# A change to a kernel

A Trainium2 kernel in Tile. Each change is traced through the code before it is run; then its result is given, and at the end why.

## The inputs

From the reference program:

~~~python
D_MODEL = 1024
BATCH = 1
SEQ = 512
DEPTH = 1
HEAD_DIM = 64
A_HEADS = 8
B_HEADS = 8
IDX_HEADS = 8
IDX_DIM = 64
DILATED_PATTERNS = ((128, 1), (512, 4), (2048, 16))
TOPK_MAX = 256
D_A = A_HEADS * HEAD_DIM
D_B = B_HEADS * HEAD_DIM
D_FF = ((8 * D_MODEL + 767) // 768) * 256
ROPE_THETA = 10000.0
RMS_EPS = 1e-6
BLOCK = 128
ATTN_SCALE = HEAD_DIM ** -0.5
IDX_SCALE = (IDX_DIM ** -0.5) * (IDX_HEADS ** -0.5)
IN_SPLITS = (D_A, D_A, D_A, D_B, HEAD_DIM, HEAD_DIM, IDX_HEADS * IDX_DIM, IDX_DIM, IDX_HEADS, D_MODEL, D_MODEL)
IN_OFFSETS = tuple(int(o) for o in np.cumsum(IN_SPLITS)[:-1])
D_IN = int(sum(IN_SPLITS))
kernel_name = 'hybrid_dilated_dsa_gated_block'
_drawn_inputs = setup_inputs
def setup_inputs(seed: int = 0) -> dict:
    key = jax.random.key(seed)
    ks = jax.random.split(key, 12)
    f32 = jnp.float32
    def dense(k, shape, fan_in):
        return jax.random.normal(k, shape, f32) * fan_in ** -0.5
    def gain(k, shape):
        return 1.0 + 0.02 * jax.random.normal(k, shape, f32)
    return {
        'x': jax.random.normal(ks[0], (BATCH, SEQ, D_MODEL), f32),
        'norm_mix': gain(ks[1], (DEPTH, D_MODEL)),
        'w_in': dense(ks[2], (DEPTH, D_MODEL, D_IN), D_MODEL),
        'w_up_a': dense(ks[3], (DEPTH, D_A, D_MODEL), D_A),
        'w_up_b': dense(ks[4], (DEPTH, D_B, D_MODEL), D_B),
        'w_out': dense(ks[5], (DEPTH, D_MODEL, D_MODEL), D_MODEL),
        'norm_ffn': gain(ks[6], (DEPTH, D_MODEL)),
        'w_gate': dense(ks[7], (DEPTH, D_MODEL, D_FF), D_MODEL),
        'w_up': dense(ks[8], (DEPTH, D_MODEL, D_FF), D_MODEL),
        'w_down': dense(ks[9], (DEPTH, D_FF, D_MODEL), D_FF),
        'norm_final': gain(ks[10], (D_MODEL,)),
    }
def setup_inputs(seed=0):
    import zlib
    import numpy as np
    out = dict(_drawn_inputs(seed))
    spreads = {}
    factors = {'norm_mix': 4.492, 'norm_ffn': 3.75, 'norm_final': 2.921}
    for name, (base, spread) in spreads.items():
        noise = np.random.default_rng([zlib.crc32(name.encode()), seed]).standard_normal(out[name].shape)
        drawn = base * np.exp(spread * noise) if base else spread * noise
        out[name] = __import__('jax').numpy.asarray(drawn.astype(out[name].dtype))
    for name, factor in factors.items():
        out[name] = (out[name] * factor).astype(out[name].dtype)
    return out
~~~

## The kernel

This version passes the check below.

~~~python
import math
from contextlib import ExitStack, contextmanager
import numpy as np
import concourse.bass as bass
import concourse.tile as tile
from concourse import mybir
from concourse._compat import with_exitstack
from concourse.masks import make_identity
F32 = mybir.dt.float32
F32R = mybir.dt.float32r
AF = mybir.ActivationFunctionType
ALU = mybir.AluOpType
P = 128
T = 512
D = 1024
KT = D // P
NB = T // P
HD = 64
NH = 8
DFF = 2816
NF = DFF // P
D_IN = 4808
TOPK = 128
EPS = 1e-6
NEG = -1.0e30
LOWEST = -3.0e38
ATTN_SCALE = HD ** -0.5
IDX_SCALE = (64 ** -0.5) * (8 ** -0.5)
QA, KA, VA, QB, KB, VB, QI, KI, WI, GA, GB = (
    0, 512, 1024, 1536, 2048, 2112, 2176, 2688, 2752, 2760, 3784)
@with_exitstack
def hybrid_block(ctx: ExitStack, tc: tile.TileContext, x, norm_mix, w_in, w_up_a, w_up_b, w_out,
                 norm_ffn, w_gate, w_up, w_down, norm_final, c_rope, c_ropeT, c_mask, out):
    nc = tc.nc
    x2 = x.rearrange("b t d -> (b t) d")
    out2 = out.rearrange("b t d -> (b t) d")
    win, wua, wub, wo = w_in[0], w_up_a[0], w_up_b[0], w_out[0]
    wg, wu, wd = w_gate[0], w_up[0], w_down[0]
    const = ctx.enter_context(tc.tile_pool(name="const", bufs=1))
    kp = ctx.enter_context(tc.tile_pool(name="kp", bufs=1))
    small = ctx.enter_context(tc.tile_pool(name="small", bufs=4))
    at_stack = ExitStack()
    wp = ctx.enter_context(tc.tile_pool(name="wp", bufs=1))
    ap = at_stack.enter_context(tc.tile_pool(name="ap", bufs=1))
    levels = {}
    @contextmanager
    def level(n):
        saved = tc.cur_priority
        tc.cur_priority = levels.get(n, 1000000 * n)
        try:
            yield
        finally:
            levels[n] = tc.cur_priority
            tc.cur_priority = saved
    def k2(dt=F32, name="k2"):
        return kp.tile([P, 512], dt, tag="k2", bufs=K2, name=name)
    K2 = 39
    RAW, WB = 5, 8
    NFP = 12
    TKL = 4
    VAB = 3
    LOWB = 1
    PRE = 2
    DV = 0
    LEAD = 8
    GAT = (1, 2, 5)
    UPA = 4
    RES = 4
    NQB = 20
    SW1, SW2 = (0,), (1,)
    SQD = (0, 1)
    WPER = (1, 0, 1)
    NWARM = 12
    W2A = 4
    SPB2 = 2
    PH = (-1,)
    IA, IB, IC = 3, 3, 3
    W2B = 4
    GSX, GSQ = 1, nc.sync
    WB0 = 2
    GTF = 1
    NSB = 2
    SQ = {0: (), 1: (0, 1), 2: (2, 3)}
    GROUPS = ((0,), (1,), (2, 3))
    KLP = 1
    SPA = (3, 3, 2, 1)
    SPB = 3
    TK = (1, 1, 1)
    DVE_T = 99
    MARGIN = 3
    ET = mybir.EngineType
    MENG = {ET.PE, ET.DVE, ET.Activation, ET.Pool}
    RT1, RT2, RT3 = 1, 1, 1
    PLO = [(0, 1)]
    PLOA = (1, 0, 1, 1)
    YB = 4
    DOTF = 1.0
    ident = const.tile([P, P], F32, name="ident")
    make_identity(nc, ident)
    xs = []
    tc.cur_priority = 1000000
    def load_x(b):
        halves = []
        for h in range(2):
            t = k2(name=f"x_{b}_{h}")
            nc.sync.dma_start(t, x2[b * P:(b + 1) * P, h * 512:(h + 1) * 512])
            halves.append(t)
        return halves
    WMAX = 512
    cnt = [0]
    MAN = [False]
    class Chunk:
        def __init__(self, src, cols, kts=KT, per=2, pool_lo=None):
            self.cols, self.kts, self.per, self.pool_lo = cols, kts, per, pool_lo
            self.n = sum(c for _, c in cols)
            self.sv = src.rearrange("(k p) c -> p k c", p=P)
            self.res, self.pending, self.fetched = [], None, []
        def done(self):
            return len(self.res) == self.kts and self.pending is None
        def view(self, tile_):
            return tile_[:, :self.per * self.n].rearrange("p (a c) -> p a c", a=self.per)
        def fetch(self):
            k0 = len(self.res) + self.per * len(self.fetched)
            raw = self.view(wp.tile([P, WMAX], F32, tag="raw", bufs=RAW, name="raw"))
            o = 0
            for c0, cn in self.cols:
                nc.sync.dma_start(raw[:, :, o:o + cn], self.sv[:, k0:k0 + self.per, c0:c0 + cn])
                o += cn
            self.fetched.append(raw)
        def more(self):
            if self.pending:
                raw, hi, lo = self.pending
                cnt[0] += 1
                who = self.pool_lo or PLO[0]
                eng = nc.gpsimd if who[cnt[0] % len(who)] else nc.vector
                eng.tensor_tensor(lo, raw, hi.bitcast(F32), op=ALU.subtract)
                self.pending = None
                return
            if not self.fetched:
                self.fetch()
            raw = self.fetched.pop(0)
            hi = self.view(wp.tile([P, WMAX], F32R, tag="whi", bufs=WB, name="whi"))
            lo = self.view(wp.tile([P, WMAX], F32R, tag="wlo", bufs=WB, name="wlo"))
            nc.scalar.activation(hi, raw, AF.Copy)
            self.res += [(hi[:, j], lo[:, j]) for j in range(self.per)]
            self.pending = (raw, hi, lo)
        def __getitem__(self, k):
            while k >= len(self.res) or (self.pending and k >= len(self.res) - self.per):
                self.more()
            return self.res[k]
    def chunk(*args, **kw):
        c = Chunk(*args, **kw)
        while not c.done():
            c.more()
        return c
    coming = []
    def ahead():
        while coming and coming[0].done():
            coming.pop(0)
        if coming:
            coming[0].more()
    def stream(*args, **kw):
        c = Chunk(*args, **kw)
        return lambda: c
    def mm3(o, l, r, start, stop):
        nc.tensor.matmul(o, l[0], r[0], start=start, stop=False)
        nc.tensor.matmul(o, l[1], r[0], start=False, stop=False)
        nc.tensor.matmul(o, l[0], r[1], start=False, stop=stop)
    ps = ctx.enter_context(tc.tile_pool(name="ps", bufs=1, space=bass.MemoryType.PSUM))
    def acc(name="acc"):
        return ps.tile([P, 512], F32, tag="acc", bufs=3, name=name)
    def trp(name="tr"):
        return ps.tile([P, 512], F32, tag="tr", bufs=2, name=name)
    def sps(name="s"):
        return ps.tile([P, 512], F32, tag="s", bufs=3, name=name)
    gs = const.tile([16, P], F32, name="gs")
    start = ExitStack()
    start.enter_context(tc.manual_schedule())
    warm = const.tile([P, 1], F32, name="warm")
    nc.scalar.activation(warm, ident[:, 0:1], AF.Sqrt)
    if GSX:
        xs.append(load_x(0))
    GSQ.dma_start(gs[0:8, :], norm_mix.rearrange("o (k p) -> (o k) p", p=P))
    GSQ.dma_start(gs[8:16, :], norm_ffn.rearrange("o (k p) -> (o k) p", p=P))
    if not GSX:
        xs.append(load_x(0))
    W_I1 = Chunk(win, [(QI, 256)], pool_lo=SW1)
    W_I2 = Chunk(win, [(QI + 256, 328)], per=1, pool_lo=SW2)
    for i in range(4):
        W_I1.fetch()
    for b in range(1, NB):
        xs.append(load_x(b))
    W_I2.fetch()
    rope = k2(name="rope").rearrange("p (b s d) -> p b s d", b=NB, s=2)
    nc.sync.dma_start(rope, c_rope)
    ropeT = ap.tile([P, 2, 512], F32, name="ropeT")
    wt = acc("warm")
    for _ in range(NWARM):
        nc.tensor.transpose(wt[:, :P], ident, ident)
    gT = const.tile([P, 16], F32, name="gT")
    def turn_g():
        gp = acc("gp")
        nc.tensor.transpose(gp[:, :16], gs, ident[:16, :16])
        nc.vector.tensor_copy(gT, gp[:, :16])
    if GTF:
        turn_g()
    def rstd_of(v, n, name, r=None, scaled=False):
        q = [small.tile([P, n], F32, tag=f"rstd{i}", name=f"{name}_{i}") for i in range(3)]
        t = small.tile([P, n], F32, tag="rstd_t", name=f"{name}_t")
        nc.scalar.activation(q[0], v, AF.Sqrt)
        nc.vector.reciprocal(q[0], q[0])
        for i, three in ((0, 3.0), (1, 12.0)):
            if n == 1:
                nc.vector.scalar_tensor_tensor(t, q[i], v, q[i], op0=ALU.mult, op1=ALU.mult)
            else:
                nc.vector.tensor_tensor(t, q[i], q[i], op=ALU.mult)
                nc.vector.tensor_tensor(t, t, v, op=ALU.mult)
            nc.vector.scalar_tensor_tensor(q[i + 1], t, three, q[i], op0=ALU.subtract, op1=ALU.mult)
        if scaled:
            return q[2]
        r = const.tile([P, n], F32, name=f"{name}_r") if r is None else r
        nc.vector.tensor_scalar(r, q[2], 0.0625, None, op0=ALU.mult)
        return r
    def mean_sq(s0, s1, n, name):
        v = small.tile([P, n], F32, tag="rstd_v", name=f"{name}_v")
        nc.vector.tensor_scalar(v, s0, 1.0 / D, EPS, op0=ALU.mult, op1=ALU.add)
        nc.vector.scalar_tensor_tensor(v, s1, 1.0 / D, v, op0=ALU.mult, op1=ALU.add)
        return v
    def row_bcast(r, name, alloc, pool=None):
        p_ = alloc("rb")
        for b in range(NB):
            nc.tensor.transpose(p_[:, b * P:(b + 1) * P], r[:, b:b + 1].to_broadcast([P, P]), ident)
        t = pool.tile([P, 512], F32, name=name) if pool else k2(name=name)
        nc.vector.tensor_copy(t, p_)
        return t
    hT = [(k2(F32R, f"hTh{k}"), k2(F32R, f"hTl{k}")) for k in range(KT)]
    rs1 = const.tile([P, NB], F32, name="rs1")
    def turn_x(bs, kk):
        n = len(bs)
        p_ = [alloc("xT") for alloc in ((trp, sps) if kk else (sps, trp))]
        for j in range(4):
            for i, b in enumerate(bs):
                k = kk + j
                nc.tensor.transpose(p_[j % 2][:, (j // 2 * n + i) * P:(j // 2 * n + i + 1) * P],
                                    xs[b][k // 4][:, (k % 4) * P:(k % 4 + 1) * P], ident)
        return p_
    def split_x(p_, bs, kk):
        n = len(bs)
        c = slice(bs[0] * P, (bs[-1] + 1) * P)
        for j in range(4):
            k = kk + j
            hi, lo = hT[k]
            src = p_[j % 2][:, j // 2 * n * P:(j // 2 + 1) * n * P]
            nc.scalar.activation(hi[:, c], src, AF.Copy, scale=gT[:, k:k + 1])
            nc.vector.scalar_tensor_tensor(lo[:, c], src, gT[:, k:k + 1], hi[:, c].bitcast(F32), op0=ALU.mult, op1=ALU.subtract)
            yield
    ssh = const.tile([P, NB, 2], F32, name="ssh")
    def square_x(b):
        for h in range(2):
            jk = ap.tile([P, 512], F32, tag="sm", bufs=4, name="junk")
            if SQD[h]:
                nc.vector.scalar_tensor_tensor(jk, xs[b][h], 1.0, xs[b][h], op0=ALU.mult, op1=ALU.mult, accum_out=ssh[:, b, h:h + 1])
            else:
                nc.scalar.activation(jk, xs[b][h], AF.Square, accum_out=ssh[:, b, h:h + 1])
    queue, later = [], []
    debt = [0.0]
    def defer(n, fn):
        if MAN[0]:
            later.append([n, fn])
        else:
            fn()
    def settle(n=1):
        for _ in range(n):
            for e in later:
                e[0] -= 1
            while any(e[0] <= 0 for e in later):
                i = next(i for i, e in enumerate(later) if e[0] <= 0)
                later.pop(i)[1]()
    def run_part():
        cost, part = queue.pop(0)
        part()
        settle()
        if MAN[0]:
            ahead()
        topk_some(TK[2])
        debt[0] -= cost
    def fill(us):
        debt[0] += us
        with level(3):
            while queue and debt[0] > 0:
                run_part()
        if not queue:
            debt[0] = min(debt[0], 0.0)
    def drain(until=0):
        with level(3):
            while len(queue) > until:
                run_part()
            if not queue:
                settle(9)
        debt[0] = 0.0
    def proj_parts(get_w, n, b, done, alloc=None):
        p_ = []
        def part(k0):
            if k0 == 0:
                p_.append((alloc or acc)("proj"))
            W = get_w()
            for k in range(k0, k0 + 4):
                hi, lo = hT[k]
                mm3(p_[0][:, :n], (hi[:, b * P:(b + 1) * P], lo[:, b * P:(b + 1) * P]), W[k], k == 0, k == KT - 1)
            if k0 + 4 == KT:
                done(p_[0])
        return [(12 * n / 2400, lambda k0=k0: part(k0)) for k0 in (0, 4)]
    def lazily(make):
        got = []
        def get():
            if not got:
                got.append(make())
            return got[0]
        return get
    def rope_to(z, src, nh, b):
        r = rs1[:, b:b + 1]
        s3 = src.rearrange("p (h d) -> p h d", d=HD)
        if nh <= 4:
            t1 = k2(name="t1")
            t1, t2 = t1[:, :nh * HD], t1[:, 256:256 + nh * HD]
        else:
            t1, t2 = k2(name="t1")[:, :nh * HD], k2(name="t2")[:, :nh * HD]
        t13 = t1.rearrange("p (h d) -> p h d", d=HD)
        t23 = t2.rearrange("p (h d) -> p h d", d=HD)
        C = rope[:, b, 0, :].unsqueeze(1).to_broadcast([P, nh, HD])
        Sn = rope[:, b, 1, 0:32].unsqueeze(1).to_broadcast([P, nh, 32])
        Sp = rope[:, b, 1, 32:64].unsqueeze(1).to_broadcast([P, nh, 32])
        nc.vector.scalar_tensor_tensor(t13, s3, r, C, op0=ALU.mult, op1=ALU.mult)
        nc.vector.scalar_tensor_tensor(t23[:, :, 0:32], s3[:, :, 32:64], r, Sn, op0=ALU.mult, op1=ALU.mult)
        nc.vector.scalar_tensor_tensor(t23[:, :, 32:64], s3[:, :, 0:32], r, Sp, op0=ALU.mult, op1=ALU.mult)
        nc.gpsimd.tensor_tensor(z, t1, t2, op=ALU.add)
    HALF = [slice(0, 64), slice(64, 128)]
    HALF = [slice(0, 64), slice(64, 128)]
    def queries(z, name):
        q = [k2(F32R, f"{name}{h}") for h in range(2)]
        for h, r in enumerate(HALF):
            nc.scalar.activation(q[h][r, :], z[r, :], AF.Copy)
        def low():
            for h, r in enumerate(HALF):
                nc.vector.tensor_tensor(q[h][HALF[1 - h], :], z[r, :], q[h][r, :].bitcast(F32), op=ALU.subtract)
        defer(1, low)
        return q
    def key_pair(z, name):
        hi, lo = k2(F32R, name + "h"), k2(F32R, name + "l")
        nc.scalar.activation(hi, z, AF.Copy)
        nc.vector.tensor_tensor(lo, z, hi.bitcast(F32), op=ALU.subtract)
        return (hi, hi), lo
    def keys(z, name):
        hi, lo = [k2(F32R, f"{name}{h}") for h in range(2)], k2(F32R, name + "l")
        for h, r in enumerate(HALF):
            nc.scalar.activation(hi[h][r, :], z[r, :], AF.Copy)
            nc.scalar.activation(hi[h][HALF[1 - h], :], z[r, :], AF.Copy)
        def low():
            for h, r in enumerate(HALF):
                (nc.gpsimd if KLP else nc.vector).tensor_tensor(lo[r, :], z[r, :], hi[h][r, :].bitcast(F32), op=ALU.subtract)
        defer(1, low)
        return hi, lo
    def key_twice(z, name):
        hi, lo = k2(F32R, name + "h"), k2(F32R, name + "l")
        r = HALF[0]
        for o in HALF:
            nc.scalar.activation(hi[o, :], z[r, :], AF.Copy)
        def low():
            for o in HALF:
                nc.vector.tensor_tensor(lo[o, :], z[r, :], hi[r, :].bitcast(F32), op=ALU.subtract)
        defer(1, low)
        return (hi, hi), lo
    def heads_T(zs, slot, name):
        p_ = acc(name)
        for b in range(NB):
            nc.tensor.transpose(p_[:, b * P:(b + 1) * P], zs[b][:, slot * P:(slot + 1) * P], ident)
        return p_
    def slot_parts(get_w, m, done):
        p_ = []
        def part(k0):
            if k0 == 0:
                p_.append(acc("slot"))
            W = get_w()
            for k in range(k0, k0 + 2):
                mm3(p_[0], (W[k][0][:, m * P:(m + 1) * P], W[k][1][:, m * P:(m + 1) * P]), hT[k], k == 0, k == KT - 1)
            if k0 + 2 == KT:
                done(p_[0])
        return [(6 * 512 / 2400, lambda k0=k0: part(k0)) for k0 in range(0, KT, 2)]
    def rope_T(p_, rows, then):
        raw, sw, z = kp.tile([P, 512], F32, tag="rp", bufs=2, name="raw"), k2(name="sw"), k2(name="z")
        nc.scalar.activation(raw, p_, AF.Copy)
        for i in range(rows // 32):
            o = 32 * (i ^ 1)
            nc.sync.dma_start(sw[32 * i:32 * i + 32, :], raw[o:o + 32, :])
        r = slice(0, rows)
        def straight():
            (nc.vector if RT1 else nc.gpsimd).tensor_tensor(z[r, :], raw[r, :], ropeT[r, 0, :], op=ALU.mult)
        def crossed():
            (nc.vector if RT2 else nc.gpsimd).tensor_tensor(sw[r, :], sw[r, :], ropeT[r, 1, :], op=ALU.mult)
            (nc.vector if RT3 else nc.gpsimd).tensor_tensor(z[r, :], z[r, :], sw[r, :], op=ALU.add)
            defer(1, lambda: then(z))
        defer(1, straight)
        defer(3, crossed)
        return raw
    def idx_parts(res, tiles):
        zs = lazily(lambda: [k2(name=f"z1_{b}") for b in range(2)] + [k2(name=f"z2_{b}") for b in range(NB)])
        z1 = lambda b: zs()[b // 2][:, (b % 2) * 256:(b % 2 + 1) * 256]
        z2 = lambda b: zs()[2 + b][:, :384]
        def done1(p_, b):
            rope_to(z1(b), p_[:, :256], 4, b)
        def done2(p_, b):
            rope_to(z2(b)[:, :320], p_[:, :320], 5, b)
            nc.gpsimd.tensor_copy(z2(b)[:, 320:384], z2(b)[:, 256:320])
            nc.vector.tensor_scalar(tiles[:, b, :], p_[:, 320:328], rs1[:, b:b + 1], IDX_SCALE, op0=ALU.mult, op1=ALU.mult)
        first = [proj_parts(lambda: W_I1, 256, b, lambda p_, b=b: roped.append(lambda: done1(p_, b)), sps if b >= SPB2 else None) for b in range(NB)]
        second = [proj_parts(lambda: W_I2, 328, b, lambda p_, b=b: done2(p_, b)) for b in range(NB)]
        def turn(i, z, slot):
            return [(0.43, lambda: res.__setitem__(i, (queries if i else key_pair)(heads_T([z(b) for b in range(NB)], slot, f"idx{i}"), f"idx{i}")))]
        return (first, second, [turn(1, z1, 0), turn(2, z1, 1)], [turn(0, z2, 2), turn(3, z2, 0), turn(4, z2, 1)])
    def mqa_parts(res):
        ws = [stream(win, [(QB + 256 * c, 256)]) for c in range(2)] + [stream(win, [(KB, 128)], per=4)]
        def done_q(i, p_):
            rope_T(p_, P, lambda z: res.__setitem__(1 + i, queries(z, f"qB{i}")))
        def done_kv(p_):
            kv.append(rope_T(p_, HD, lambda z: res.__setitem__(0, key_twice(z, "kB"))))
        def turn_v():
            t_ = acc("vT")
            for b in range(NB):
                nc.tensor.transpose(t_[:, b * HD:(b + 1) * HD], kv[0][HALF[1], b * P:(b + 1) * P], ident[HALF[1], HALF[1]])
            v = vb()
            for b in range(NB):
                src = t_[:, b * HD:(b + 1) * HD]
                nc.scalar.activation(v[:, b, 0:64], src, AF.Copy, scale=rs1[:, b:b + 1])
                nc.vector.scalar_tensor_tensor(v[:, b, 64:128], src, rs1[:, b:b + 1],
                                               v[:, b, 0:64].bitcast(F32), op0=ALU.mult, op1=ALU.subtract)
        kv = []
        return ([slot_parts(ws[2], 0, done_kv)] +
                [slot_parts(ws[i // 2], i % 2, lambda p_, i=i: done_q(i, p_)) for i in range(4)], [(0.43, turn_v)], ws)
    va = {}
    def va_parts(c):
        get_w = stream(win, [(VA + 256 * c, 256)])
        def done(p_, b):
            for pr in (2 * c, 2 * c + 1):
                if b == 0:
                    va[pr] = ap.tile([P, NB, 2, P], F32R, tag="va", bufs=VAB, name=f"va{pr}")
                src = p_[:, pr % 2 * P:(pr % 2 + 1) * P].rearrange("p (s d) -> p s d", s=2)
                vh, vl = va[pr][:, b, :, 0:64], va[pr][:, b, :, 64:128]
                nc.scalar.activation(vh, src, AF.Copy, scale=rs1[:, b:b + 1])
                defer(1, lambda vl=vl, src=src, vh=vh: nc.vector.scalar_tensor_tensor(
                    vl, src, rs1[:, b:b + 1], vh.bitcast(F32), op0=ALU.mult, op1=ALU.subtract))
        return [proj_parts(get_w, 256, b, lambda p_, b=b: done(p_, b)) for b in range(NB)], get_w
    qkA = {}
    def qka_parts(pr):
        get_w = stream(win, [(QA + P * pr, P), (KA + P * pr, P)])
        qkA[pr] = {}
        def done(m, p_):
            rope_T(p_, P, lambda z: qkA[pr].__setitem__(m, (keys if m else queries)(z, f"qk{m}A{pr}")))
        return [slot_parts(get_w, m, lambda p_, m=m: done(m, p_)) for m in range(2)], get_w
    def gate_parts(base, c, store):
        get_w = stream(win, [(base + c * 256, 256)])
        def part(m, k0, p_):
            if k0 == 0:
                p_.append(acc("gate"))
            W = get_w()
            for k in range(k0, k0 + 2):
                l = (W[k][0][:, m * P:(m + 1) * P], W[k][1][:, m * P:(m + 1) * P])
                mm3(p_[0], l, hT[k], k == 0, k == KT - 1)
            if k0 + 2 == KT:
                t = k2(name="gate")
                nc.vector.tensor_tensor(t, p_[0], rb1[0], op=ALU.mult)
                defer(1, lambda: nc.scalar.activation(t, t, AF.Tanh, scale=0.5))
                store.append(t)
        res = []
        for m in range(2):
            p_ = []
            res.append([(6 * 512 / 2400, lambda m=m, k0=k0, p_=p_: part(m, k0, p_)) for k0 in range(0, KT, 2)])
        return res, get_w
    def flat(*lists):
        return [x for l in lists for x in l]
    def qk(o, q, k, half, b, w):
        r = HALF[half]
        qs = slice(b * P, (b + 1) * P)
        return [(o[:, :w], q[half][:, qs], k[0][half][:, :w]), (o[:, :w], q[half][r, qs], k[1][r, :w])]
    def qk_units(units, name):
        tiles = [sps(name) for _ in units]
        mms = [qk(t, q, k, half, b, (b + 1) * P) for t, (q, k, half, b) in zip(tiles, units)]
        for i in range(2):
            for m in mms:
                nc.tensor.matmul(*m[i], start=i == 0, stop=i == 1)
        return tiles
    zero = const.tile([P, P], F32, name="zero")
    nc.gpsimd.memset(zero, 0.0)
    maskb = {0: const.tile([P, P], F32, name="maskb0")}
    nc.gpsimd.affine_select(out=maskb[0], in_=zero, compare_op=ALU.is_ge, fill=NEG, base=0,
                            pattern=[[-1, P]], channel_multiplier=1)
    top, cur = {}, {}
    def topk_ops():
        for r in range(TOPK // 8):
            for b in (3, 2, 1):
                src = score[b] if r == 0 else cur[b]
                yield nc.vector.max(top[b][:, 8 * r:8 * r + 8], src[:, :(b + 1) * P])
            if r < TOPK // 8 - 1:
                for b in (3, 2, 1):
                    w = (b + 1) * P
                    src = score[b] if r == 0 else cur[b]
                    yield nc.vector.match_replace(cur[b][:, :w], top[b][:, 8 * r:8 * r + 8], src[:, :w], LOWEST)
        for b in (3, 2, 1):
            w = (b + 1) * P
            thr = top[b][:, TOPK - 1:TOPK]
            need = small.tile([P, 1], F32, name="need")
            e0 = ap.tile([P, TOPK], F32, tag="e0", bufs=1, name="e0")
            yield nc.vector.tensor_scalar(e0, top[b], thr, None, op0=ALU.is_equal, op1=ALU.add, accum_out=need)
            eq = ap.tile([P, 512], F32, tag="eq", bufs=1, name="eq")[:, :w]
            yield nc.vector.tensor_scalar(eq, score[b][:, :w], thr, None, op0=ALU.is_equal)
            cs = cur[b][:, :w]
            yield nc.vector.tensor_tensor_scan(cs, eq, eq, 0.0, op0=ALU.add, op1=ALU.bypass)
            yield nc.vector.scalar_tensor_tensor(eq, cs, need, eq, op0=ALU.is_le, op1=ALU.mult)
            yield nc.vector.scalar_tensor_tensor(eq, score[b][:, :w], thr, eq, op0=ALU.is_gt, op1=ALU.add)
            yield nc.vector.tensor_scalar(score[b][:, :w], eq, 1.0, -NEG, op0=ALU.subtract, op1=ALU.mult)
            maskb[b] = score[b]
    topk = []
    def topk_some(n):
        with level(TKL):
            for _ in range(n):
                if topk and next(topk[0], None) is None:
                    topk.clear()
    PTW = 3 * 384 + 512
    def pt_view(t, j0, n, c0, c):
        v = bass.AP(tensor=t.tensor, offset=t.offset + j0 * 384 + c0, ap=[t.ap[0], [384, n], [1, c]])
        return v
    class Head:
        def __init__(self, q, k, half, mask, v, store):
            self.q, self.k, self.half, self.mask, self.v, self.store = q, k, half, mask, v, store
            self.ph = self.pl = None
        def softmax(self, p_, b):
            w = (b + 1) * P
            sm = ap.tile([P, 512], F32, tag="sm", bufs=4, name="sm")[:, :w]
            st = small.tile([P, 3], F32, name="st", bufs=8)
            nc.vector.tensor_tensor_reduce(sm, p_[:, :w], self.mask(b), -ATTN_SCALE, 3.0e38, ALU.add, ALU.min, st[:, 0:1])
            nc.scalar.activation(sm, sm, AF.Exp, bias=st[:, 0:1], scale=-1.0, accum_out=st[:, 1:2])
            return sm, st
        def normalise(self, sm, st):
            nc.vector.reciprocal(st[:, 2:3], st[:, 1:2])
            nc.gpsimd.tensor_scalar(sm, sm, st[:, 2:3], 1.0, op0=ALU.mult, op1=ALU.mult)
        def turn(self, sm, b):
            if self.ph is None:
                self.ph = ap.tile([P, PTW], F32R, tag="pth", bufs=2, name="pth")
                self.pl = ap.tile([P, PTW], F32R, tag="ptl", bufs=2, name="ptl")
            t_ = trp("pT")
            for j in range(b + 1):
                nc.tensor.transpose(t_[:, j * P:(j + 1) * P], sm[:, j * P:(j + 1) * P], ident)
            oh = pt_view(self.ph, 0, b + 1, b * P, P)
            ol = pt_view(self.pl, 0, b + 1, b * P, P)
            t3 = t_[:, :(b + 1) * P].rearrange("p (j c) -> p j c", c=P)
            nc.scalar.activation(oh, t3, AF.Copy)
            return lambda: nc.vector.tensor_tensor(ol, t3, oh.bitcast(F32), op=ALU.subtract)
        def values(self):
            y = sps("y")
            for j in range(NB):
                ph, pl = (t[:, j * 512:j * 384 + 512] for t in (self.ph, self.pl))
                v = self.v(j)
                if j == NB - 1:
                    nc.tensor.matmul(y[0:64, j * P:], v[:, 0:64], pl, start=False, stop=False)
                nc.tensor.matmul(y[:, j * P:], v, ph, start=j == 0, stop=j == NB - 1)
                if j < NB - 1:
                    nc.tensor.matmul(y[0:64, j * P:], v[:, 0:64], pl, start=False, stop=False)
            low = ap.tile([64, 512], F32, tag="low", bufs=LOWB, name="low")
            nc.scalar.activation(low, y[64:128, :], AF.Copy)
            to = self.store()
            return lambda: nc.vector.tensor_tensor(to, y[0:64, :], low, op=ALU.add)
    heads = {}
    turning, ready = [], []
    def attn_step(t, make, us):
        units = []
        for half, u in ((0, t), (1, t - 2)):
            if 0 <= u < 32:
                if u % 4 == 0:
                    heads[half] = make(u // 4, half)
                units.append((heads[half], 3 - u % 4))
        with level(2):
            tiles = qk_units([(h.q, h.k, h.half, b) for h, b in units], "sc") if units else []
            new = [(h, *h.softmax(p_, b), b) for (h, b), p_ in zip(units, tiles)]
            topk_some(TK[0])
            late = [h.values() for h in ready]
            ready.clear()
            for h, sm, st, b in turning:
                late.append(h.turn(sm, b))
                if b == 0:
                    ready.append(h)
            for h, sm, st, b in new:
                h.normalise(sm, st)
            for fn in late:
                topk_some(TK[1])
                fn()
            turning[:] = new
        fill(us)
    def split(y):
        yh, yl = k2(F32R, "yh"), k2(F32R, "yl")
        nc.scalar.activation(yh, y, AF.Copy)
        nc.vector.tensor_tensor(yl, y, yh.bitcast(F32), op=ALU.subtract)
        return yh, yl
    def up_tile(W, y, m, p_):
        for k in range(4):
            l = (W[k][0][:, m * P:(m + 1) * P], W[k][1][:, m * P:(m + 1) * P])
            mm3(p_, l, y[k], k == 0, k == 3)
        return p_
    def up_parts(get_w, y, m, j):
        p_ = []
        def part(k0):
            if k0 == 0:
                p_.append(acc("up"))
            W = get_w()
            for k in range(k0, k0 + 2):
                mm3(p_[0], (W[k][0][:, j * P:(j + 1) * P], W[k][1][:, j * P:(j + 1) * P]), y[k], k == 0, k == 3)
            if k0 == 2:
                nc.vector.scalar_tensor_tensor(mA[m], mA[m], 1.0, p_[0], op0=ALU.add, op1=ALU.mult)
        return [(6 * 512 / 2400, lambda k0=k0: part(k0)) for k0 in (0, 2)]
    yA, yB = {}, {}
    mA, mB, mT = [], [], []
    vb = lazily(lambda: ap.tile([P, NB, P], F32R, name="vb"))
    def head_of(pr, half):
        rows = HALF[half]
        def store():
            if half == 0:
                if pr < 4:
                    yA[pr] = kp.tile([P, 512], F32, tag="y", bufs=YB, name=f"A{pr}y")
                else:
                    yB[pr - 4] = ap.tile([P, 512], F32, tag="eq" if pr == 7 else "cur", bufs=1 if pr == 7 else 3, name=f"B{pr}y")
            return (yA[pr] if pr < 4 else yB[pr - 4])[rows, :]
        if pr < 4:
            q, k = qkA[pr][0], qkA[pr][1]
            return Head(q, k, half, lambda b: lc[:, (3 - b) * P:], lambda j: va[pr][:, j, half], store)
        return Head(bT[pr - 3], bT[0], half, lambda b: maskb[b][:, :(b + 1) * P], lambda j: vb()[:, j], store)
    wis = const.tile([P, NB, 8], F32, name="wis")
    idxT, bT = {}, {}
    roped = []
    first, second, turn1, turn2 = idx_parts(idxT, wis)
    (V0, _), (P0, _) = va_parts(0), qka_parts(0)
    def weights(n, limit):
        for _ in range(n):
            if not W_I1.done():
                W_I1.more()
            elif len(W_I2.res) < limit or W_I2.pending:
                W_I2.more()
    def turns(bs):
        return [(lambda kk=kk: turned.append((turn_x(bs, kk), kk))) for kk in (0, 4)]
    turned = []
    for t in turns(GROUPS[0]):
        t()
    if not GTF:
        turn_g()
    for bs, after in zip(GROUPS, GROUPS[1:] + ((),)):
        if bs[0] == 0:
            weights(WB0, 0)
        for p_, kk in turned:
            for _ in split_x(p_, bs, kk):
                weights(WPER[bs[0]], 4 if bs[0] else 0)
        turned.clear()
        todo = turns(after) if after else []
        for b in bs:
            for _, part in first[b]:
                part()
                if todo:
                    todo.pop(0)()
        for b in SQ[bs[0]]:
            square_x(b)
    weights(W2A, 8)
    rstd_of(mean_sq(ssh[:, :, 0], ssh[:, :, 1], NB, "rs1"), NB, "rs1", rs1)
    weights(W2B, 8)
    for f in roped:
        f()
        weights(2, 8)
    start.close()
    pe_order = ExitStack()
    pe_order.enter_context(tc.manual_schedule(engines={mybir.EngineType.PE}))
    nc.sync.dma_start(ropeT, c_ropeT)
    queue += flat(*second[:NSB])
    drain()
    rb1 = [row_bcast(rs1, "rb1", acc)]
    for i in range(2):
        nc.gpsimd.tensor_tensor(ropeT[:, i, :], ropeT[:, i, :], rb1[0], op=ALU.mult)
    queue += flat(turn1[0], *second[NSB:NSB + 1], turn1[1], *second[NSB + 1:], P0[0][:IA], turn2[0], P0[0][IA:IB], turn2[1], P0[0][IB:IC], turn2[2], P0[0][IC:])
    drain()
    lc = ap.tile([P, 512], F32, name="lc")
    nc.sync.dma_start(lc, c_mask)
    queue += flat(P0[1], *V0)
    score = {}
    for b in (3, 2, 1):
        w = (b + 1) * P
        score[b] = sc = ap.tile([P, 512], F32, tag="score", bufs=3, name=f"score{b}")
        sp = k2(name="scorep") if PH[0] >= 0 else None
        for hp in range(4):
            for s, p_ in enumerate(qk_units([(idxT[1 + hp], idxT[0], s, b) for s in range(2)], "dots")):
                h = 2 * hp + s
                rl = ap.tile([P, 512], F32, tag="sm", bufs=4, name="relu")
                nc.scalar.activation(rl[:, :w], p_[:, :w], AF.Relu)
                eng, to = (nc.gpsimd, sp) if h in PH else (nc.vector, sc)
                if h == 0 or h == PH[0]:
                    eng.tensor_scalar(to[:, :w], rl[:, :w], wis[:, b, h:h + 1], 1.0, op0=ALU.mult, op1=ALU.mult)
                else:
                    eng.scalar_tensor_tensor(to[:, :w], rl[:, :w], wis[:, b, h:h + 1], to[:, :w], op0=ALU.mult, op1=ALU.add)
                if sp is not None and h == NH - 1:
                    nc.vector.tensor_tensor(sc[:, :w], sc[:, :w], sp[:, :w], op=ALU.add)
            fill(DOTF)
        nc.gpsimd.affine_select(out=sc[:, b * P:w], in_=sc[:, b * P:w], compare_op=ALU.is_ge, fill=LOWEST, base=0,
                                pattern=[[-1, P]], channel_multiplier=1)
    drain()
    for b in (3, 2, 1):
        top[b] = const.tile([P, TOPK], F32, name=f"top{b}")
        cur[b] = ap.tile([P, 512], F32, tag="cur", bufs=3, name=f"cur{b}")
    topk.append(topk_ops())
    PLO[0] = PLOA
    (P1, w1), (P2, w2), (P3, w3) = [qka_parts(pr) for pr in (1, 2, 3)]
    V1, wv1 = va_parts(1)
    B, TV, (*wq, wkv) = mqa_parts(bT)
    G, wg_ = zip(*[gate_parts(base, c, store) for base, store in ((GA, mA), (GB, mB)) for c in range(4)])
    seq = [flat(*P1), flat(*P2), flat(*P3), B[0], flat(*V1), flat(*B[1:3]), flat(*B[3:], TV)]
    for i, at in enumerate(GAT):
        seq[at] = seq[at] + flat(*G[i])
    queue += flat(*seq)
    order = [c() for c in (w1, w2, w3, wkv, wv1, *wq, *wg_)]
    for g in G[len(GAT):]:
        queue += flat(*g)
    yS = []
    for c in range(UPA):
        get_u = stream(wua, [(c * 256, 256)], kts=4)
        order.append(get_u())
        for j in range(2):
            queue += up_parts(get_u, yS, 2 * c + j, j)
    if UPA:
        def split_a(i):
            return (0.0, lambda: yS.append(split(yA[i])))
        at = len(queue) - 4 * UPA
        for i in range(4):
            queue.insert(at - SPA[i] + i, split_a(i))
        def split_b(i):
            return (0.0, lambda: yBs.append(split(yB[i])))
        at = len(queue) - SPB
        for i in range(3):
            queue.insert(at + i, split_b(i))
    yBs = []
    total = len(queue)
    until = {t: total - queue.index(part) - 1 for t, part in ((3, P1[1][-1]), (7, P2[1][-1]), (11, V1[3][-1]), (15, TV[0]))}
    until = {t: n - MARGIN for t, n in until.items()}
    until[16] = until[15]
    coming += order
    with level(3):
        for _ in range(LEAD):
            ahead()
    drain(total - queue.index(P1[0][PRE]) - 1)
    dv_order = ExitStack()
    if DV:
        dv_order.enter_context(tc.manual_schedule(engines=MENG))
        MAN[0] = True
    else:
        topk_some(999)
    costs = sum(c for c, _ in queue[:len(queue) - until[16]])
    qa = costs / 15.5
    qb = sum(c for c, _ in queue[len(queue) - until[16]:len(queue) - RES]) / NQB
    for t in range(36):
        if t in until and len(queue) > until[t]:
            drain(until[t])
        if t == 16:
            topk_some(999)
        if t == DVE_T:
            dv_order.close()
            MAN[0] = False
        attn_step(t, head_of, qa if t < 16 else qb)
        if t == 34:
            drain(RES)
    with level(2):
        for fn in [h.values() for h in ready]:
            fn()
    drain()
    dv_order.close()
    MAN[0] = False
    pe_order.close()
    tc.cur_priority = 8000000
    PLO[0] = (0, 1)
    x1 = [load_x(b) for b in range(NB)]
    yA = yS or [split(yA[i]) for i in range(4)]
    for c in range(UPA, 4):
        U = chunk(wua, [(c * 256, 256)], kts=4)
        for j in range(2):
            t = mA[2 * c + j]
            u_ = up_tile(U, yA, j, acc("up"))
            nc.vector.scalar_tensor_tensor(t, t, 1.0, u_, op0=ALU.add, op1=ALU.mult)
    yB = yBs + [split(yB[i]) for i in range(len(yBs), 4)]
    for c in range(4):
        U = chunk(wub, [(c * 256, 256)], kts=4)
        us = [acc("up") for j in range(2)]
        for ks in ((0, 1, 2), (3,)):
            for j in range(2):
                for k in ks:
                    mm3(us[j], (U[k][0][:, j * P:(j + 1) * P], U[k][1][:, j * P:(j + 1) * P]), yB[k], k == 0, k == 3)
        for j in range(2):
            m = 2 * c + j
            t, t2, u_ = mA[m], mB[m], us[j]
            nc.vector.scalar_tensor_tensor(t2, t2, 1.0, u_, op0=ALU.add, op1=ALU.mult)
            nc.vector.tensor_tensor(t, t, t2, op=ALU.add)
            hi, lo = k2(F32R, f"mh{m}"), k2(F32R, f"ml{m}")
            nc.scalar.activation(hi, t, AF.Copy)
            nc.vector.tensor_tensor(lo, t, hi.bitcast(F32), op=ALU.subtract)
            mT.append((hi, lo))
    at_stack.close()
    fp = ctx.enter_context(tc.tile_pool(name="fp", bufs=1))
    ssh2 = const.tile([P, NB, 2], F32, name="ssh2")
    XT = (acc, trp)
    h2 = []
    for h in range(2):
        W = chunk(wo, [(512 * h, 512)], per=1)
        po = [alloc("x1") for alloc in ((sps, sps, sps, trp) if h == 0 else (trp, sps, sps, sps))]
        for k in range(KT):
            for b in range(NB):
                mm3(po[b], (mT[k][0][:, b * P:(b + 1) * P], mT[k][1][:, b * P:(b + 1) * P]), W[k], k == 0, k == KT - 1)
        for b in range(NB):
            nc.vector.scalar_tensor_tensor(x1[b][h], po[b], 0.5, x1[b][h], op0=ALU.mult, op1=ALU.add)
        for k in range(4 * h, 4 * h + 4):
            t_ = (XT[h])("x1T")
            for b in range(NB):
                nc.tensor.transpose(t_[:, b * P:(b + 1) * P], x1[b][h][:, (k % 4) * P:(k % 4 + 1) * P], ident)
            hi, lo = k2(F32R, f"h2h{k}"), k2(F32R, f"h2l{k}")
            nc.scalar.activation(hi, t_, AF.Copy, scale=gT[:, 8 + k:9 + k])
            nc.vector.scalar_tensor_tensor(lo, t_, gT[:, 8 + k:9 + k], hi.bitcast(F32), op0=ALU.mult, op1=ALU.subtract)
            h2.append((hi, lo))
        for b in range(NB):
            jk = k2(name="junk")
            nc.scalar.activation(jk, x1[b][h], AF.Square, accum_out=ssh2[:, b, h:h + 1])
    rs2 = rstd_of(mean_sq(ssh2[:, :, 0], ssh2[:, :, 1], NB, "rs2"), NB, "rs2")
    rb2 = row_bcast(rs2, "rb2", trp, fp)
    gF = fp.tile([P, D], F32, name="gF")
    actT = []
    for f in range(0, NF, 2):
        G = []
        W = chunk(wg, [(f * P, 256)])
        for j in range(2):
            p_ = acc("g")
            for k in range(KT):
                mm3(p_, (W[k][0][:, j * P:(j + 1) * P], W[k][1][:, j * P:(j + 1) * P]), h2[k], k == 0, k == KT - 1)
            g = fp.tile([P, 512], F32, tag="g", bufs=3, name="g")
            nc.vector.tensor_tensor(g, p_, rb2, op=ALU.mult)
            nc.scalar.activation(g, g, AF.Silu)
            G.append(g)
        W = chunk(wu, [(f * P, 256)])
        for j in range(2):
            p_ = acc("u")
            for k in range(KT):
                mm3(p_, (W[k][0][:, j * P:(j + 1) * P], W[k][1][:, j * P:(j + 1) * P]), h2[k], k == 0, k == KT - 1)
            u = fp.tile([P, 512], F32, tag="u", bufs=2, name="u")
            nc.vector.tensor_tensor(u, p_, rb2, op=ALU.mult)
            nc.vector.tensor_tensor(u, u, G[j], op=ALU.mult)
            if f < NFP:
                hi, lo = fp.tile([P, 512], F32R, name=f"ah{f + j}"), fp.tile([P, 512], F32R, name=f"al{f + j}")
            else:
                tag = "y" if f + j >= NF - 2 else "rp" if f + j == NF - 3 else "k2"
                hi, lo = [kp.tile([P, 512], F32R, tag=tag, bufs={"y": YB, "rp": 2, "k2": K2}[tag], name=f"a{n}{f + j}") for n in "hl"]
            nc.scalar.activation(hi, u, AF.Copy)
            nc.vector.tensor_tensor(lo, u, hi.bitcast(F32), op=ALU.subtract)
            actT.append((hi, lo))
    nc.sync.dma_start(gF, bass.AP(tensor=norm_final.tensor, offset=norm_final.offset, ap=[[0, P], [1, D]]))
    banks = [trp, trp, sps, sps, sps, acc, acc, acc]
    po = {(b, h): banks[2 * b + h](f"o{b}{h}") for b in range(NB) for h in range(2)}
    LAST = 4
    W = {}
    for f in range(NF):
        for h in range(2):
            W[f, h] = chunk(wd[f * P:(f + 1) * P], [(512 * h, 512)], kts=1, per=1)[0]
        if f < NF - LAST:
            for b in range(NB):
                for h in range(2):
                    mm3(po[b, h], (actT[f][0][:, b * P:(b + 1) * P], actT[f][1][:, b * P:(b + 1) * P]), W[f, h], f == 0, False)
    for i in range(2):
        nc.gpsimd.tensor_scalar(gF[:, i * 512:(i + 1) * 512], gF[:, i * 512:(i + 1) * 512], 0.0625, 1.0, op0=ALU.mult, op1=ALU.mult)
    for b in range(NB):
        v = None
        for h in range(2):
            for f in range(NF - LAST, NF):
                mm3(po[b, h], (actT[f][0][:, b * P:(b + 1) * P], actT[f][1][:, b * P:(b + 1) * P]), W[f, h], False, f == NF - 1)
            o = x1[b][h]
            nc.vector.tensor_tensor(o, po[b, h], o, op=ALU.add)
            ss = small.tile([P, 1], F32, name="ss3")
            jk = fp.tile([P, 512], F32, tag="g", bufs=3, name="jk")
            nc.scalar.activation(jk, o, AF.Square, accum_out=ss)
            nc.gpsimd.tensor_tensor(o, o, gF[:, h * 512:(h + 1) * 512], op=ALU.mult)
            v2 = small.tile([P, 1], F32, name="v3")
            nc.vector.tensor_scalar(v2, ss, 1.0 / D, EPS if v is None else v, op0=ALU.mult, op1=ALU.add)
            v = v2
        rs3 = rstd_of(v, 1, f"rs3_{b}", scaled=True)
        nc.vector.tensor_scalar(x1[b][0], x1[b][0], rs3, None, op0=ALU.mult)
        nc.sync.dma_start(out2[b * P:(b + 1) * P, 0:512], x1[b][0])
        nc.scalar.activation(x1[b][1], x1[b][1], AF.Copy, scale=rs3)
        nc.sync.dma_start(out2[b * P:(b + 1) * P, 512:1024], x1[b][1])
def _constants():
    half = HD // 2
    inv = (10000.0 ** (-np.arange(half) / half)).astype(np.float32)
    ang = np.arange(T, dtype=np.float32)[:, None] * inv[None, :]
    c, s = np.cos(ang.astype(np.float64)), np.sin(ang.astype(np.float64))
    tab = np.stack([np.concatenate([c, c], 1), np.concatenate([-s, s], 1)], 1).astype(np.float32)
    tabT = np.ascontiguousarray(np.tile(tab.transpose(2, 1, 0), (2, 1, 1)))
    tab = np.ascontiguousarray(tab.reshape(NB, P, 2, HD).transpose(1, 0, 2, 3))
    d = 384 + np.arange(P)[:, None] - np.arange(512)[None, :]
    n = (d <= 128).astype(int) + (d % 4 == 0) + (d % 16 == 0)
    n[d < 0] = 0
    mask = np.where(n > 0, np.log(np.maximum(n, 1)) / ATTN_SCALE, NEG).astype(np.float32)
    return tab, tabT, mask
_INS = ['x', 'norm_mix', 'w_in', 'w_up_a', 'w_up_b', 'w_out', 'norm_ffn', 'w_gate', 'w_up', 'w_down', 'norm_final']
_OUTS = [((1, 512, 1024), 'float32')]
def kernel(**inputs):
    import concourse.bacc as _bacc
    from concourse.bass_utils import run_bass_kernel_spmd as _run
    nc = _bacc.Bacc("TRN2", target_bir_lowering=False, num_devices=1)
    arrays, args = {}, []
    c_rope, c_ropeT, c_mask = _constants()
    given = {name: np.ascontiguousarray(inputs[name]) for name in _INS}
    given.update(c_rope=c_rope, c_ropeT=c_ropeT, c_mask=c_mask)
    for name, a in given.items():
        arrays[f"in_{name}"] = a
        args.append(nc.dram_tensor(f"in_{name}", a.shape, mybir.dt.from_np(a.dtype), kind="ExternalInput").ap())
    for i, (shape, dtype) in enumerate(_OUTS):
        args.append(nc.dram_tensor(f"out_{i}", shape, mybir.dt.from_np(np.dtype(dtype)), kind="ExternalOutput").ap())
    with tile.TileContext(nc) as tc:
        hybrid_block(tc, *args)
    r = _run(nc, [arrays], core_ids=[0])
    return r.results[0]["out_0"]
~~~

## The check

Each version is built for the chip and then run in the instruction-level simulator with its race detector on. The run must end, and the outputs must be finite and agree with the reference within bounds. A version can fail by a data race, a semaphore race, a deadlock, NaN or inf, wrong values, a read of memory that it has not written, or a refusal by the build. The simulator fills memory that was never written with NaN and refuses most reads of bytes that still belong to an earlier tile. Tile gives a tile its slot at its first write; tiles of one tag take their slots in the order in which the code first writes them, while other ready work may be reordered; a deadlock over slots is found when the kernel is built. The race detector takes semaphore waits and drains, with what follows from them, as order. Queue order serves between TensorE's matmuls and transposes, except in the row-tile case below; on another engine it does not order a compute instruction's write after an earlier compute instruction's read, whatever the distance. It also counts as data races, when nothing orders them, two engines on one PSUM bank and 32-partition quadrant, reads included; two matmuls from different row tiles of one tiling mode into one bank and quadrant; and two Pool instructions in which different Q7 cores both read or both write the same 16 partitions, the cores being counted from each operand's start partition. A wait on an engine's compute instruction covers its earlier compute instructions. Most reads of SBUF or PSUM bytes last written under another tensor's name are refused, padding included.

## Change 1, to the kernel above

~~~diff
--- before.py
+++ after.py
@@ -142,7 +142,7 @@
             hi = self.view(wp.tile([P, WMAX], F32R, tag="whi", bufs=WB, name="whi"))
             lo = self.view(wp.tile([P, WMAX], F32R, tag="wlo", bufs=WB, name="wlo"))
             nc.scalar.activation(hi, raw, AF.Copy)
-            self.res += [(hi[:, j], lo[:, j]) for j in range(self.per)]
+            self.res += [(raw.bitcast(F32R)[:, j], lo[:, j]) for j in range(self.per)]
             self.pending = (raw, hi, lo)
         def __getitem__(self, k):
             while k >= len(self.res) or (self.pending and k >= len(self.res) - self.per):
~~~

### Trace

1. The diff has one hunk, in `Chunk.more`. `self.res` now holds `raw.bitcast(F32R)[:, j]` in place of `hi[:, j]` as the first half of each weight pair. It touches tag `raw` (`bufs=RAW`, 5), tag `whi` (`bufs=WB`, 8), and the operand that every `mm3` reads as `l[0]` or `r[0]`. Shapes and indices stay the same.

2. Shape and name: `raw` is the result of `self.view(...)`, [P, per, n] in 4-byte elements. A bitcast to F32R keeps the size, so `[:, j]` gives [P, n] as `hi[:, j]` did. The DMA in `fetch` writes all `n` columns of each `a` before use, through the `self.cols` loop. No byte is unwritten.

3. Lifetimes before the change: `raw` is read by `nc.scalar.activation(hi, raw, AF.Copy)` and by the subtraction into `lo`, and is free after that. Matmuls held only `whi` and `wlo`, with 8 slots each. Now every matmul over a chunk also holds its `raw`, and only 5 slots exist. Can the 5 slots hold what must be live together?

4. `W_I1 = Chunk(win, [(QI, 256)], pool_lo=SW1)` has kts=8, per=2, so 4 raws. `W_I2 = Chunk(win, [(QI + 256, 328)], per=1, ...)` has 8 raws. At the start four `W_I1.fetch()` and one `W_I2.fetch()` take all 5 slots.

5. First trips. Group (0,): `weights(WB0, 0)` makes 2 `more` calls, then 8 yields of `split_x` make 8 more. `W_I1` needs 8 calls (4 copies, 4 subtractions), so it finishes; the other two calls do nothing because limit is 0. Group (1,): `WPER[1]` is 0. No new raw appears in either group.

6. Group (2, 3): `WPER[2]` is 1, limit 4. Yield 0 copies W_I2 k=0, yield 1 subtracts, yield 2 calls `fetch` for k=1, the sixth raw. It needs the slot of W_I1's raw 0, which holds k=0 and 1. Its readers now include the matmuls of `first[2]` and `first[3]`, whose parts are written only after this `split_x` loop.

7. Does anything let those matmuls go first? `first[3]` follows `first[2]` on TensorE, and `first[2]` at k=7 reads `hT[7]` for blocks 2 and 3. The ScalarE copy into `hT[7]` stands behind the copy of W_I2 k=1 in written order, and that copy waits for the sixth raw's DMA. ScalarE is strict FIFO, as the Trainium skill's TensorE page says. With `tc.manual_schedule()` in force over `start`, this is a cycle: DMA on slot, slot on matmuls, matmuls on ScalarE, ScalarE on DMA.

8. Does the finding rest on what the argument-less `manual_schedule()` covers? Suppose ScalarE could be reordered there. The second phase runs under `manual_schedule(engines={PE})`, with `second` a list of `proj_parts(lambda: W_I2, 328, b, ...)` for b = 0..3. `second[0]` reads all of W_I2's k = 0..7. The raws of k = 0..4 are also read by `second[1]`, `second[2]` and `second[3]`, which stand after `second[0]` on TensorE. After W_I1 leaves, 5 slots hold k = 0..4 at most; k=5 waits for raw k=0, held until `second[3]`, while `second[0]` waits on TensorE for k=5. That cycle needs only TensorE's order, so it closes on its own.

9. Other places. `chunk(wo, ..., per=1)` also needs 8 raws, but each k's matmuls for four `po` tiles read only that k, so slots can free one by one. Two-per chunks of 4 raws fit alone.

10. Values: is a raw fp32 bit pattern as an F32R operand rounded like `hi`? If the engine did not round, raw plus `lo` would count the low part twice. The Trainium skill does not say how TensorE reads such bits, nor whether a verifier wants a rounding producer. Both remain open and would matter only if the kernel could be scheduled, or if the builder inspects the operand first.

11. Races: the matmuls' reads of `raw` are tracked on the same tile, so the next DMA into the slot waits for them; that wait is exactly the trouble.

12. Ranking: the slot cycle on tag `raw` follows from printed counts, 8 raws live against 5 slots, and is found as the kernel is scheduled. A refusal of the unrounded F32R operand is the main alternative, and wrong values come behind it. The forecast is a deadlock.

Verdict before the run: it deadlocks (chance of passing: 3 in 100).

### Result

The version deadlocked.

~~~text
DeadlockException: Deadlock detected!
Tile raw_316 (needed by I-317, InstDMACopy from kernel.py::127) is waiting for a slot of tag 'raw' (without tag= or offset=, a tile's tag is its name) of pool 'wp' (bufs=5); all of that tag's slots are held by raw_109, raw_89, raw_91, raw_93, raw_95.
If the tiles on a line above must be live at the same time, raise bufs= for their tag or give some of them another tag.
  line 921, in kernel: with tile.TileContext(nc) as tc:
~~~

## Trying a fix

Step 6 found it: raw_316 is `W_I2`'s second raw, the sixth; raw_89, raw_91, raw_93, raw_95 are `W_I1`'s and raw_109 is `W_I2`'s first. `raw` now lives as long as `wlo`, so it needs `wlo`'s 8 slots, which `whi` can partly give.

~~~diff
--- before.py
+++ after.py
@@ -56,5 +56,5 @@
         return kp.tile([P, 512], dt, tag="k2", bufs=K2, name=name)
     K2 = 39
-    RAW, WB = 5, 8
+    RAW, WB = 8, 8
     NFP = 12
     TKL = 4
@@ -140,5 +140,5 @@
                 self.fetch()
             raw = self.fetched.pop(0)
-            hi = self.view(wp.tile([P, WMAX], F32R, tag="whi", bufs=WB, name="whi"))
+            hi = self.view(wp.tile([P, WMAX], F32R, tag="whi", bufs=5, name="whi"))
             lo = self.view(wp.tile([P, WMAX], F32R, tag="wlo", bufs=WB, name="wlo"))
             nc.scalar.activation(hi, raw, AF.Copy)
~~~

Eight raws match the eight `wlo` slots, which the same matmuls release, and `whi` now ends at the subtraction, so 5 suffice. The total stays 21 slots of 2 KiB per partition. `W_I1` plus four tiles of `W_I2`, all of `W_I2`, and the last eight `wd` tiles each fill 8. The larger risk is hidden behind the deadlock: the DMA-written operand is not rounded to F32R, so the build may refuse it or the values may count `lo` twice. Chance of passing: 45 in 100.

The patched version was refused by the build.

~~~text
DOES NOT COMPILE: [INTERNAL_ERROR] [NCC_INLA001] Unhandled exception with message: === BIR verification failed ===
Reason: Instruction output is consumed by FP32r matmult I-201 but is not rounded to FP32r
Instruction: I-90
Opcode: DMACopy
Instruction Source: (DMACopy: I-90)Source Kernel "kernel:"File "kernel.py",line 127
Output index: 0
Argument AP:
Access Pattern: [[512,128],[256,2],[1,256]]
Offset: 0
Memory Location: {raw_89}@SB<0,113888>(128x2048)#Internal DebugInfo: <raw_89||[128, 512]>
[cut]
~~~

### A second try, on top of the first

The slot fault of the first try is gone; the unrounded operand, which step 10 left open, now shows. I-90 is the DMA at `kernel.py` line 127, likely the one in `fetch`. It writes `raw_89`, 128 partitions of 2048 bytes, as plain fp32, and the matmul I-201 reads those bytes through `raw.bitcast(F32R)`. The bitcast renames bits without rounding them; the ScalarE copy rounded only `hi`, which no matmul reads any more. The change's line set this off, for every `Chunk`. The end of the message is cut. A repair that keeps the matmuls on `raw` can make the writer of `raw` round, and must then keep the unrounded weight for `lo`. A GpSimd DMA may cast, and the DMA page counts a float32r destination as a cast, so `raw` lands rounded and `whi` takes the fp32 source.

~~~diff
--- before.py
+++ after.py
@@ -122,10 +122,12 @@
         def fetch(self):
             k0 = len(self.res) + self.per * len(self.fetched)
-            raw = self.view(wp.tile([P, WMAX], F32, tag="raw", bufs=RAW, name="raw"))
+            raw = self.view(wp.tile([P, WMAX], F32R, tag="raw", bufs=RAW, name="raw"))
+            hi = self.view(wp.tile([P, WMAX], F32, tag="whi", bufs=5, name="whi"))
             o = 0
             for c0, cn in self.cols:
-                nc.sync.dma_start(raw[:, :, o:o + cn], self.sv[:, k0:k0 + self.per, c0:c0 + cn])
+                nc.gpsimd.dma_start(raw[:, :, o:o + cn], self.sv[:, k0:k0 + self.per, c0:c0 + cn])
+                nc.sync.dma_start(hi[:, :, o:o + cn], self.sv[:, k0:k0 + self.per, c0:c0 + cn])
                 o += cn
-            self.fetched.append(raw)
+            self.fetched.append((raw, hi))
         def more(self):
             if self.pending:
@@ -134,13 +136,11 @@
                 who = self.pool_lo or PLO[0]
                 eng = nc.gpsimd if who[cnt[0] % len(who)] else nc.vector
-                eng.tensor_tensor(lo, raw, hi.bitcast(F32), op=ALU.subtract)
+                eng.tensor_tensor(lo, hi, raw.bitcast(F32), op=ALU.subtract)
                 self.pending = None
                 return
             if not self.fetched:
                 self.fetch()
-            raw = self.fetched.pop(0)
-            hi = self.view(wp.tile([P, WMAX], F32R, tag="whi", bufs=5, name="whi"))
+            raw, hi = self.fetched.pop(0)
             lo = self.view(wp.tile([P, WMAX], F32R, tag="wlo", bufs=WB, name="wlo"))
-            nc.scalar.activation(hi, raw, AF.Copy)
             self.res += [(raw.bitcast(F32R)[:, j], lo[:, j]) for j in range(self.per)]
             self.pending = (raw, hi, lo)
~~~

Every matmul operand from `Chunk` is then written with an F32R output, and `lo` is the exact remainder of that rounding, so hi plus lo gives the weight once. Slots stay at 21: eight `raw`, five `whi`, eight `wlo`, and five prefetches fit the five `whi`. The risk is the casting DMA: the build may not count it as rounding, or the simulator may round it differently from the matmul. The Pool queue also gains waits on slots. Chance of passing: 55 in 100.

The patched version passed the check.

The pass confirms that eight slots for the tile that the matmuls hold end the deadlock and that the build takes a GpSimd DMA from fp32 into an F32R tile as rounded; the patched version was not run on a chip. It cures both faults and keeps matmuls reading the landed `raw`, without the ScalarE copy. It gives up the single fetch: each weight is loaded twice, once through GpSimd. In slots it is the kernel before the change with the two tags exchanged: `raw` is now the rounded tile with 8 and `whi` the fp32 source with 5, and the rounding has moved from ScalarE to a DMA. So the pair that stands for the weight is `raw` plus `lo`, not `hi` plus `lo`, and `lo`, itself an F32R output, holds the remainder rounded in turn. The slot fault that the second try names was change 1's, not the first try's. `whi` at 5 was not tested alone.

## Why change 1 failed

A tile's slot frees only after its last use, and a new tile of that tag waits while all its slots are held; the deadlock message shows that wait for `raw`. Before the change, the copy into `hi` and the subtraction into `lo` were the last readers, both written in `more`, while matmuls held `whi` and `wlo`, 8 slots each.

The second fault has its own rule, from the build's verification: bytes that an FP32r matmul consumes, where a load of a kernel input or a ScalarE copy writes them, must be rounded to it by that instruction. A bitcast writes nothing. The F32R copy into `hi` met that rule before the change.

On a chip. The build stops while the instructions are being ordered, so no program exists and nothing reaches a chip.

The trace in hindsight. Steps 6 and 7 decided the deadlock: a sixth raw, wanted before its slot's readers are written. Step 12's "8 raws live against 5 slots" counts demand; the stop came with five held and a sixth wanted.

Step 7 rests on what `manual_schedule()` enforces, which is not printed; the message agrees with it. It is wrong that `first[2]` reads `hT[7]` for blocks 2 and 3: its slice is block 2 alone, but one split copy writes both, so the cycle stands.

Step 3 says too much with "every matmul": of the three in `mm3`, one reads only the `lo` half of the weight, and the other two hold `raw`.

Step 9 leaves out the last `wd` chunks: with `LAST` = 4 and two halves, eight raws are written before the closing loop that reads them. No run tested whether five slots would serve there.

Step 10's doubt about a rounding producer was right: the first try met that refusal once the slots sufficed. Step 12 ranked the two in the order in which they appeared. Its question about values was never run on the plain bitcast, since the patched version rounds `raw` and takes `lo` from that result.

To carry over. When an edit makes later instructions, such as matmuls, read a staging tile instead of its copy, recount that tag's live tiles from first write to the new last reader, against its `bufs`, at each place where the next fetch is written before those readers. A shortfall there deadlocks only where those readers cannot run ahead of the fetch. Then ask what else the copy supplied, such as rounding to the matmul's dtype.
